# A change to a kernel

A Trainium2 kernel in raw Bass. Each change is traced through the code before it is run; then its result is given, and at the end why.

## The inputs

From the reference program:

~~~python
D_MODEL = 1024
BATCH = 1
SEQ = 256
DEPTH = 1
CHUNK = 64
N_META = 16
POOL_WIDTH = 512
POOL_WINDOWS = (2, 4, 8, 16)
POOL_GROUPS = len(POOL_WINDOWS)
POOL_GROUP_DIM = POOL_WIDTH // POOL_GROUPS
POOL_OUT_DIM = D_MODEL // POOL_GROUPS
CONV_WIDTH = 512
CONV_KERNEL = 31
N_BRANCHES = 2
IN_COLS = POOL_WIDTH + 2 * CONV_WIDTH + N_BRANCHES * D_MODEL
N_EXPERTS = 32
TOP_K = 4
D_EXPERT = D_MODEL
SWIGLU_LIMIT = 7.0
SWIGLU_ALPHA = 1.702
MOE_BLOCK = 256
RMS_EPS = 1e-5
LN_EPS = 1e-5
kernel_name = "hybrid_pool_conformerconv_moe_block"
_drawn_inputs = setup_inputs
def setup_inputs(seed: int = 0) -> dict:
    key = jax.random.key(seed)
    ks = jax.random.split(key, 24)
    f32 = jnp.float32
    n = lambda k, s, sc: jax.random.normal(k, s, f32) * sc
    L_ = DEPTH
    return {
        "x": n(ks[0], (BATCH, SEQ, D_MODEL), 1.0),
        "meta_tokens": n(ks[1], (N_META, D_MODEL), 1.0),
        "norm_mix_g": 1.0 + n(ks[2], (L_, D_MODEL), 0.05),
        "w_in": n(ks[3], (L_, D_MODEL, IN_COLS), D_MODEL ** -0.5),
        "b_in": n(ks[4], (L_, IN_COLS), 0.02),
        "w_pool_grp": n(ks[5], (L_, POOL_GROUPS, POOL_GROUP_DIM, POOL_OUT_DIM), POOL_GROUP_DIM ** -0.5),
        "pool_scale": 1.0 + n(ks[6], (L_, D_MODEL), 0.1),
        "w_dwconv": n(ks[7], (L_, CONV_KERNEL, CONV_WIDTH), CONV_KERNEL ** -0.5),
        "b_dwconv": n(ks[8], (L_, CONV_WIDTH), 0.02),
        "conv_ln_g": 1.0 + n(ks[9], (L_, CONV_WIDTH), 0.05),
        "conv_ln_b": n(ks[10], (L_, CONV_WIDTH), 0.02),
        "w_pw2": n(ks[11], (L_, CONV_WIDTH, D_MODEL), CONV_WIDTH ** -0.5),
        "b_pw2": n(ks[12], (L_, D_MODEL), 0.02),
        "w_out": n(ks[13], (L_, D_MODEL, D_MODEL), D_MODEL ** -0.5),
        "norm_ffn_g": 1.0 + n(ks[14], (L_, D_MODEL), 0.05),
        "router_w": n(ks[15], (L_, D_MODEL, N_EXPERTS), D_MODEL ** -0.5),
        "router_b": n(ks[16], (L_, N_EXPERTS), 0.01),
        "w_gate_up": n(ks[17], (L_, N_EXPERTS, D_MODEL, 2 * D_EXPERT), D_MODEL ** -0.5),
        "b_gate_up": n(ks[18], (L_, N_EXPERTS, 2 * D_EXPERT), 0.02),
        "w_down": n(ks[19], (L_, N_EXPERTS, D_EXPERT, D_MODEL), D_EXPERT ** -0.5),
        "b_down": n(ks[20], (L_, N_EXPERTS, D_MODEL), 0.02),
        "norm_final_g": 1.0 + n(ks[21], (D_MODEL,), 0.05),
    }
def setup_inputs(seed=0):
    import zlib
    import numpy as np
    out = dict(_drawn_inputs(seed))
    spreads = {}
    factors = {'b_gate_up': 5.768, 'b_down': 6.568}
    for name, (base, spread) in spreads.items():
        noise = np.random.default_rng([zlib.crc32(name.encode()), seed]).standard_normal(out[name].shape)
        drawn = base * np.exp(spread * noise) if base else spread * noise
        out[name] = __import__('jax').numpy.asarray(drawn.astype(out[name].dtype))
    for name, factor in factors.items():
        out[name] = (out[name] * factor).astype(out[name].dtype)
    return out
~~~

## The kernel

This version passes the check below. Parts that the changes do not touch are left out, as marked.

~~~python
from contextlib import ExitStack
import concourse.bass as bass
from concourse import mybir
ALU = mybir.AluOpType
ACT = mybir.ActivationFunctionType
F32 = mybir.dt.float32
I32 = mybir.dt.int32
U32 = mybir.dt.uint32
AX_X = mybir.AxisListType.X
P = 128
RMS_EPS = 1e-5
LN_EPS = 1e-5
SWIGLU_LIMIT = 7.0
SWIGLU_ALPHA = 1.702
TOP_K = 4
POOL_WINDOWS = (2, 4, 8, 16)
SLOTS = 64
def block_kernel(nc, x, meta_tokens, norm_mix_g, w_in, b_in, w_pool_grp, pool_scale, w_dwconv, b_dwconv,
                 conv_ln_g, conv_ln_b, w_pw2, b_pw2, w_out, norm_ffn_g, router_w, router_b, w_gate_up,
                 b_gate_up, w_down, b_down, norm_final_g, out):
    SEQ, D = x.shape[1], x.shape[2]
    META = meta_tokens.shape[0]
    L = SEQ + META
    CW = w_dwconv.shape[2]
    TAPS = w_dwconv.shape[1]
    E = router_w.shape[2]
    F = w_down.shape[2]
    KC = D // P
    FC = F // P
    CC = CW // P
    TT = SEQ // P
    PAIRS = E // 2
    PAD = TAPS - 1 - META
    LP = L + PAD
    assert (KC, FC, CC, TT, E) == (8, 8, 4, 2, 32) and PAD >= 0
    with ExitStack() as ctx:
        def sb(name, shape, dt=F32):
            return ctx.enter_context(nc.sbuf_tensor(name, shape, dt))
        def sem(name):
            return ctx.enter_context(nc.semaphore(name))
        gu_ring = sb("gu_ring", [P, 16, 2 * F])
        dn_ring = sb("dn_ring", [P, 4, 2 * D])
        h = sb("h", [P, TT, D])
        hs = sb("hs", [P, TT, D])
# ... lines 45 to 50 left out
        spread = sb("spread", [P, 2, SEQ])
# ... lines 52 to 54 left out
        ident = sb("ident", [P, P])
        iota = sb("iota", [P, 2 * SLOTS])
        ss = sb("ss", [P, 8])
        rstd = sb("rstd", [P, 8])
# ... lines 59 to 68 left out
        ps = ctx.enter_context(nc.psum_tensor("ps", [P, 8, 512], F32))
        weighf = weigh[:, :, :, :, :].rearrange("p a b c d -> p (a b c d)")
        ones = weighf[:, 0:P]
# ... lines 72 to 77 left out
        junk_ffn = work[:, :, :].rearrange("p a b -> p (a b)")
        dnf = dn_ring[:, :, :].rearrange("p a b -> p (a b)")
        cut = [0]
        def take(a, b):
            o = cut[0]
            cut[0] += a * b
            assert cut[0] <= 8 * D
            return dnf[:, o:o + a * b].rearrange("p (a b) -> p a b", b=b)
# ... lines 86 to 88 left out
        wpool = take(CC, 256)
        conv = take(CC, SEQ)
        sumA = take(CC, L)
        sq = sumA[:, :, :].rearrange("p a b -> p (a b)")[:, 0:CC * SEQ].rearrange("p (a b) -> p a b", b=SEQ)
        cvsig = uT[:, :, :].rearrange("p a b -> p (a b)")[:, 0:CC * SEQ].rearrange("p (a b) -> p a b", b=SEQ)
        hT = xnT[:, :, 0:SEQ]
        rw = take(KC, E)
        chosen = take(TT * TOP_K, E).rearrange("p (t k) e -> p t k e", t=TT)
        lgT = sig[:, 0:SEQ]
        lnr = spread[:, 0, :]
        workf = work[:, :, :].rearrange("p a b -> p (a b)")
        gtsig = workf[:, 0:3 * L].rearrange("p (a b) -> p a b", b=L)
        sumB = workf[:, 0:3 * L].rearrange("p (a b) -> p a b", b=L)
        gasig = acts[:, :, :].rearrange("p a b -> p (a b)").rearrange("p (a b) -> p a b", b=SEQ)
        stage = acts[:, 0, 0:2 * P].rearrange("p (a b) -> p a b", b=P)
        gbsig = hs[:, :, :].rearrange("p a b -> p (a b)").rearrange("p (a b) -> p a b", b=SEQ)
        mixf = mix[:, :, :].rearrange("p a b -> p (a b)")
        meta = mixf[0:META, 0:D]
        junk = mixf[:, D:2 * D]
        rows = {}
        n = 0
        for name, ap in (("b_in", b_in), ("b_dw", b_dwconv), ("ln_g", conv_ln_g), ("ln_b", conv_ln_b),
                         ("b_pw2", b_pw2), ("scale", pool_scale), ("g_mix", norm_mix_g), ("g_ffn", norm_ffn_g)):
            k = ap.shape[1] // P
            rows[name] = (n, k, ap)
            n += k
        assert n <= P and TAPS * CC <= P
        ON_ACT = ("b_in", "g_mix", "b_dw", "ln_g")
        ON_SP = ("ln_b", "b_pw2", "scale", "g_ffn")
        def col(name, m, k=1):
            o = rows[name][0] + m
            return par[:, 0, o:o + k]
        def tap(k, c):
            return par[:, 1, k * CC + c:k * CC + c + 1]
        def wide(ap, k, w):
            return ap.unsqueeze(2).to_broadcast([P, k, w])
        def bank(b, a, w):
            return ps[:, b, 0:a * w].rearrange("p (a w) -> p a w", w=w)
        BLOCKS = [("v", CW, 12), ("gt", 2 * CW, 14), ("u", 0, 0), ("gA", 3 * CW, 2), ("gA", 3 * CW + 512, 4),
                  ("gB", 3 * CW + D, 6), ("gB", 3 * CW + D + 512, 8)]
        def win_block(i):
            s = BLOCKS[i][2]
            return gu_ring[:, s:s + 2, :].rearrange("p a b -> p (a b)").rearrange("p (k n) -> p k n", n=512)
        pw2_sb = gu_ring[:, 10:12, :].rearrange("p a b -> p (a b)").rearrange("p (c n) -> p c n", n=D)
        wout_sb = gu_ring[:, 12:16, :].rearrange("p a b -> p (a b)").rearrange("p (c n) -> p c n", n=D)
        gfin = workf
        outb = gu_ring[:, 1:3, 0:D]
        junk2 = gu_ring[:, 3, 0:D]
        x_in = [sem(f"x_in{t}") for t in range(TT)]
        meta_in = sem("meta_in")
        stage_clear = sem("stage_clear")
        stage_in = sem("stage_in")
        wpool_in = sem("wpool_in")
        router_in = sem("router_in")
        win_in = [sem(f"win_in{i}") for i in range(8)]
        pw2_in = sem("pw2_in")
        wout_in = sem("wout_in")
        consts_a = sem("consts_a")
        consts_made = sem("consts_made")
        squared = sem("squared")
        meaned = sem("meaned")
        rooted = sem("rooted")
        inverted = sem("inverted")
        scaled = sem("scaled")
        x_turned = sem("x_turned")
        par_turned = sem("par_turned")
        par_ready = sem("par_ready")
        xnT_ready = sem("xnT_ready")
        pads_made = sem("pads_made")
        proj_done = sem("proj_done")
        proj_read = sem("proj_read")
        glu_ready = sem("glu_ready")
        conv_step = sem("conv_step")
# ... lines 162 to 224 left out
        gfin_in = sem("gfin_in")
        out_ready = sem("out_ready")
        stored = sem("stored")
        AHEAD = (11, 9, 7, 5, 3, 1)
        NP = 28
        STEPS = PAIRS + 2 * E
        block = ctx.enter_context(nc.Block())
        @block.sync
        def _(sp):
            for t in range(TT):
                sp.dma_start(h[:, t, :], x[0, t * P:(t + 1) * P, :]).then_inc(x_in[t], 16)
            sp.dma_start(meta, meta_tokens).then_inc(meta_in, 16)
            sp.wait_ge(stage_clear, 1)
            for name in ON_SP:
# ... lines 239 to 242 left out
            def load_block(i, j, part):
                c0 = BLOCKS[i][1]
                w = 512 // part
                for q in range(part):
                    sp.dma_start(win_block(i)[:, :, q * w:(q + 1) * w],
                                 w_in[0, :, c0 + q * w:c0 + (q + 1) * w].rearrange("(k p) n -> p k n", p=P)
                                 ).then_inc(win_in[j + q], 16)
# ... lines 250 to 259 left out
            def load_gu(e, j):
                k = j % KC
                sp.dma_start(gu_ring[:, j, :], w_gate_up[0, e, k * P:(k + 1) * P, :]).then_inc(gu_in[j], 16)
            def load_dn(e, f):
                sp.dma_start(dn_ring[:, f, :].rearrange("p (j n) -> p j n", j=2),
                             w_down[0, e, 2 * f * P:2 * (f + 1) * P, :].rearrange("(j p) n -> p j n", p=P)
                             ).then_inc(dn_in[f], 16)
            def load_bias(e, i):
                sp.dma_start(bias[0:4, i, :], b_gate_up[0, e, :].rearrange("(r c) -> r c", c=512)
                             ).then_inc(bias_in[i], 16)
                sp.dma_start(bias[4:6, i, :], b_down[0, e, :].rearrange("(r c) -> r c", c=512)
                             ).then_inc(bias_in[i], 16)
# ... lines 272 to 287 left out
            def load_gu_of(e, i, n, k):
                sp.wait_ge(gu_used, 16 * (n - 1) + i * KC + k + 1)
                load_gu(e, i * KC + k)
            def load_bias_of(e, i, n):
                sp.wait_ge(dn_used, 8 * (n - 1) + 4 * i + 1)
                load_bias(e, i)
            def load_dn_of(e, i, n):
                for f in range(4):
                    sp.wait_ge(dn_used, 8 * n + 4 * (i - 1) + f + 1)
                    load_dn(e, f)
            def load_step(n, ahead=0):
                for j in range(2 * KC):
                    if j == ahead:
                        load_dn_of(2 * n - 1, 1, n - 1)
                    load_gu_of(2 * n + j // KC, j // KC, n, j % KC)
                    if j == max(KC - 1, ahead - 1):
                        load_bias_of(2 * n, 0, n)
                load_bias_of(2 * n + 1, 1, n)
                load_dn_of(2 * n, 0, n)
            for n, ahead in enumerate(AHEAD, 1):
                load_step(n, ahead)
            with sp.Fori(1 + len(AHEAD), PAIRS) as n:
# ... lines 310 to 315 left out
                    with sp.Fori(0, E) as e:
                        n = PAIRS + E * r + e
                        for i in range(2):
                            for k in range(KC):
                                load_gu_of(e, i, n, k)
                            load_bias_of(e, i, n)
                        load_dn_of(e, 0, n)
                        load_dn_of(e, 1, n)
                sp.wait_ge(act_ready, 2 * STEPS)
            sp.wait_ge(act_ready, 2 * PAIRS)
            sp.dma_start(gfin, norm_final_g.partition_broadcast(P)).then_inc(gfin_in, 16)
            for t in range(TT):
                sp.wait_ge(out_ready, t + 1)
                sp.dma_start(out[0, t * P:(t + 1) * P, :], outb[:, t, :]).then_inc(stored, 16)
            sp.wait_ge(stored, 16 * TT)
        @block.gpsimd
        def _(pool):
            nc.gpsimd.memset(ident[:], 0.0).then_inc(consts_a, 1)
            nc.gpsimd.memset(ones[:], 1.0).then_inc(consts_a, 1)
            nc.gpsimd.memset(seg[:, :, :], 0.0).then_inc(consts_a, 1)
            pool.wait_ge(consts_a, 1)
            nc.gpsimd.affine_select(out=ident[:], in_=ident[:], compare_op=ALU.not_equal, fill=1.0, base=0,
                                    pattern=[[-1, P]], channel_multiplier=1).then_inc(consts_made, 1)
            pool.wait_ge(consts_a, 3)
            nc.gpsimd.affine_select(out=seg[:, :, :], in_=seg[:, :, :], compare_op=ALU.not_equal, fill=1.0, base=0,
                                    pattern=[[-1, 6], [0, SLOTS]], channel_multiplier=1).then_inc(consts_made, 1)
            nc.gpsimd.affine_select(out=earlier[:], in_=ones[:], compare_op=ALU.is_gt, fill=0.0, base=0,
                                    pattern=[[1, P]], channel_multiplier=-1).then_inc(consts_made, 1)
            nc.gpsimd.iota(iota[:], pattern=[[1, 2 * SLOTS]], base=0, channel_multiplier=0,
                           allow_small_or_imprecise_dtypes=True).then_inc(consts_made, 1)
            pool.wait_ge(proj_read, 12)
            pool.wait_ge(glu_ready, 4)
            src, dst = uT, sumA
            for lv in range(4):
                w = 1 << lv
                if lv:
                    pool.wait_ge(pool_step, lv)
                so, do = (1 if lv == 2 else 0), (1 if lv in (1, 3) else 0)
                so = 1 if lv in (2,) else 0
                lo = 2 * w - 1
                nc.gpsimd.tensor_tensor(dst[:, lv - do:CC - do, lo:L], src[:, lv - so:CC - so, lo:L],
                                        src[:, lv - so:CC - so, lo - w:L - w], ALU.add).then_inc(pool_step, 1)
                src, dst = (sumA, sumB) if lv % 2 == 0 else (sumB, sumA)
            pool.wait_ge(pool_step, 4)
            for g, w in enumerate(POOL_WINDOWS):
                s = (sumA[:, g, META:L] if g % 2 == 0 else sumB[:, g - 1, META:L])
                nc.gpsimd.tensor_scalar(s, s, 1.0 / w, None, ALU.mult).then_inc(pool_step, 1)
            for g in range(CC):
                s = (sumA[:, g, META:L] if g % 2 == 0 else sumB[:, g - 1, META:L])
                pool.wait_ge(pool_step, 5 + g)
                nc.gpsimd.tensor_tensor(uT[:, g, META:L], s, uT[:, g, META:L], ALU.subtract).then_inc(pooled, 1)
            for m in range(KC):
                pool.wait_ge(proj_read, 12 + m + 1)
                pool.wait_ge(ya_ready, m + 1)
                nc.gpsimd.tensor_tensor(mix[:, m, :], mix[:, m, :], gasig[:, m % 4, :], ALU.mult
                                        ).then_inc(ya_gated, 1)
        @block.scalar
        def _(act):
            act.wait_ge(stage_clear, 1)
            for name in ON_ACT:
                r0, k, ap = rows[name]
                act.dma_start(stage[r0:r0 + k, 0, :], ap.rearrange("o (r c) -> (o r) c", c=P)).then_inc(stage_in, 16)
            def root(i, k, rows_=P):
                act.wait_ge(meaned, k)
                nc.scalar.activation(ss[0:rows_, i:i + 1], ss[0:rows_, i:i + 1], ACT.Sqrt).then_inc(rooted, 1)
            for i in range(TT + 1):
                root(i, i + 1, P if i < TT else META)
            def evacuate(n, dst, func, name, m, w=SEQ):
                act.wait_ge(proj_done, n + 1)
                nc.scalar.activation(dst, ps[:, n % 4, 0:w], func, bias=col("b_in", m)).then_inc(proj_read, 1)
            act.wait_ge(par_ready, 1)
            for c in range(CC):
                evacuate(c, glu[:, c, PAD:LP], ACT.Identity, "b_in", CC + c, L)
            for c in range(CC):
                if c == 3:
                    act.wait_ge(glu_ready, 1)
                evacuate(4 + c, gtsig[:, c % 3, :], ACT.Sigmoid, "b_in", 2 * CC + c, L)
            for c in range(CC):
                evacuate(8 + c, uT[:, c, :], ACT.Identity, "b_in", c, L)
            for m in range(4):
                evacuate(12 + m, gasig[:, m, :], ACT.Sigmoid, "b_in", 3 * CC + m)
            for m in range(KC):
                act.wait_ge(pool_done, 2 * (m // 2) + 2)
                nc.scalar.activation(mix[:, m, :], ps[:, 4 + m // 2, (m % 2) * SEQ:(m % 2 + 1) * SEQ], ACT.Copy,
                                     scale=col("scale", m)).then_inc(ya_ready, 1)
            for m in range(4, KC):
                act.wait_ge(ya_gated, m - 3)
                evacuate(12 + m, gasig[:, m % 4, :], ACT.Sigmoid, "b_in", 3 * CC + m)
            for m in range(KC):
                evacuate(20 + m, gbsig[:, m, :], ACT.Sigmoid, "b_in", 3 * CC + KC + m)
                if m == 0:
                    act.wait_ge(centred, 1)
                    act.wait_ge(pooled, 4)
                    nc.scalar.activation(sq, conv, ACT.Square).then_inc(ln_squared, 1)
                if m == 2:
                    act.wait_ge(var_ready, 1)
                    nc.scalar.activation(lnr, lnr, ACT.Sqrt).then_inc(dev_ready, 1)
                if m == 4:
                    act.wait_ge(normed, 1)
                    for c in range(CC):
                        nc.scalar.activation(conv[:, c, :], conv[:, c, :], ACT.Identity, bias=col("ln_b", c),
                                             scale=col("ln_g", c)).then_inc(affine_done, 1)
                    act.wait_ge(affine_done, CC)
                    nc.scalar.activation(cvsig, conv, ACT.Sigmoid).then_inc(cvsig_ready, 1)
            for t in range(TT):
                root(3 + t, TT + 1 + t + 1)
            for t in range(TT):
                act.wait_ge(negmax_ready, t + 1)
                nc.scalar.activation(expl[:, t, :], logits[:, t, :], ACT.Exp, bias=negmax[:, t:t + 1]
                                     ).then_inc(exp_ready, 1)
            def step(n):
                act.wait_ge(turned, n + 1)
                nc.scalar.activation(spread[:, :, :], bank(6, 2, SEQ), ACT.Copy).then_inc(spread_ready, 1)
                for i in range(2):
                    act.wait_ge(clamped, 4 * n + 2 * i + 1)
                    nc.scalar.activation(sig[:, :], work[:, 0, :], ACT.Sigmoid, scale=SWIGLU_ALPHA
                                         ).then_inc(sig_ready, 1)
                    act.wait_ge(act_turned, 2 * n + i + 1)
                    nc.scalar.activation(actT[:, i, :, :], bank(4 + i, FC // 2, P), ACT.Copy).then_inc(actT_ready, 1)
                for i in range(2):
                    act.wait_ge(dn_used, 8 * n + 4 * (i + 1))
                    nc.scalar.activation(acts[:, i, :], ps[:, 6 + i, :], ACT.Copy).then_inc(y_ready, 1)
            with act.Fori(0, PAIRS) as n:
                step(n)
            act.wait_ge(h_added, 4 * PAIRS + 4)
            act.wait_ge(flag_ready, 1)
            over = act.value_load(flag[0:1, 0:1], min_val=0, max_val=1)
            with act.If(over):
                with act.Fori(PAIRS, STEPS) as n:
                    step(n)
                act.wait_ge(h_added, 4 * STEPS + 4)
            for t in range(TT):
                root(5 + t, 2 * TT + 1 + t + 1)
        @block.vector
        def _(dve):
            nc.vector.memset(stage, 0.0).then_inc(stage_clear, 1)
            nc.vector.memset(glu[:, :, 0:PAD], 0.0).then_inc(pads_made, 1)
            def mean(i, k, src, scratch, rows_=P):
                if k > 1:
                    dve.wait_ge(squared, k - 1)
                nc.vector.scalar_tensor_tensor(scratch, src, 1.0, src, ALU.mult, ALU.mult,
                                               accum_out=ss[0:rows_, i:i + 1]).then_inc(squared, 1)
                dve.wait_ge(squared, k)
                nc.vector.tensor_scalar(ss[0:rows_, i:i + 1], ss[0:rows_, i:i + 1], 1.0 / D, RMS_EPS, ALU.mult,
                                        ALU.add).then_inc(meaned, 1)
            def invert(i, k, rows_=P):
                dve.wait_ge(rooted, k)
                nc.vector.reciprocal(rstd[0:rows_, i:i + 1], ss[0:rows_, i:i + 1]).then_inc(inverted, 1)
                dve.wait_ge(inverted, k)
            tiles = [(P, h[:, t, :], hs[:, t, :], x_in[t]) for t in range(TT)] + [(META, meta, meta, meta_in)]
            def norm_in(i):
                n, src, dst, _ = tiles[i]
                invert(i, i + 1, n)
                nc.vector.tensor_scalar(dst, src, rstd[0:n, i:i + 1], None, ALU.mult).then_inc(scaled, 1)
            for i, (n, src, _, loaded) in enumerate(tiles):
                dve.wait_ge(loaded, 16)
                mean(i, i + 1, src, junk[0:n, :], n)
                if i:
                    norm_in(i - 1)
            norm_in(TT)
            dve.wait_ge(par_turned, 1)
            nc.vector.tensor_copy(par[:, :, :], bank(2, 2, P)).then_inc(par_ready, 1)
            dve.wait_ge(par_ready, 1)
            for q in range(2 * TT):
                t, hf = q // 2, q % 2
                dve.wait_ge(x_turned, q + 1)
                nc.vector.tensor_tensor(xnT[:, 4 * hf:4 * hf + 4, META + t * P:META + (t + 1) * P], bank(4 + q, 4, P),
                                        wide(col("g_mix", 4 * hf, 4), 4, P), ALU.mult).then_inc(xnT_ready, 1)
            dve.wait_ge(x_turned, 2 * TT + 1)
            nc.vector.tensor_tensor(xnT[:, :, 0:META], bank(0, KC, META), wide(col("g_mix", 0, KC), KC, META),
                                    ALU.mult).then_inc(xnT_ready, 1)
            for c in range(CC):
                dve.wait_ge(proj_read, 4 + c + 1)
                nc.vector.tensor_tensor(glu[:, c, PAD:LP], glu[:, c, PAD:LP], gtsig[:, c % 3, :], ALU.mult
                                        ).then_inc(glu_ready, 1)
            dve.wait_ge(pads_made, 1)
            dve.wait_ge(glu_ready, 4)
            for k in range(TAPS):
                for c in range(CC):
                    if k == 0:
                        ins = nc.vector.tensor_scalar(conv[:, c, :], glu[:, c, 0:SEQ], tap(0, c), col("b_dw", c),
                                                      ALU.mult, ALU.add)
                    else:
                        dve.wait_ge(conv_step, CC * (k - 1) + c + 1)
# ... lines 500 to 503 left out
            nc.vector.scalar_tensor_tensor(conv, ps[:, 4, 0:SEQ].unsqueeze(1).to_broadcast([P, CC, SEQ]), -1.0 / CW,
                                           conv, ALU.mult, ALU.add).then_inc(centred, 1)
            dve.wait_ge(var_summed, 1)
            nc.vector.tensor_scalar(lnr, ps[:, 5, 0:SEQ], 1.0 / CW, LN_EPS, ALU.mult, ALU.add
# ... lines 508 to 510 left out
            dve.wait_ge(lnr_ready, 1)
            nc.vector.tensor_tensor(conv, conv, lnr.unsqueeze(1).to_broadcast([P, CC, SEQ]), ALU.mult
                                    ).then_inc(normed, 1)
            dve.wait_ge(cvsig_ready, 1)
            nc.vector.tensor_tensor(conv, conv, cvsig, ALU.mult).then_inc(silu_ready, 1)
            dve.wait_ge(proj_read, NP)
            dve.wait_ge(ya_gated, KC)
            for q in range(KC // 2):
                dve.wait_ge(pw2_done, q + 1)
                for m in (2 * q, 2 * q + 1):
                    nc.vector.scalar_tensor_tensor(gbsig[:, m, :], ps[:, 4 + q, (m % 2) * SEQ:(m % 2 + 1) * SEQ],
                                                   col("b_pw2", m), gbsig[:, m, :], ALU.add, ALU.mult
                                                   ).then_inc(yb_gated, 1)
                dve.wait_ge(yb_gated, 2 * q + 2)
                nc.vector.tensor_tensor(mix[:, 2 * q:2 * q + 2, :], mix[:, 2 * q:2 * q + 2, :],
                                        gbsig[:, 2 * q:2 * q + 2, :], ALU.add).then_inc(mix_ready, 1)
            def turn_gain(t):
                for hf in range(2):
                    dve.wait_ge(hs_turned, 2 * t + hf + 1)
                    nc.vector.tensor_tensor(hT[:, 4 * hf:4 * hf + 4, t * P:(t + 1) * P], bank(4 + 2 * t + hf, 4, P),
                                            wide(col("g_ffn", 4 * hf, 4), 4, P), ALU.mult).then_inc(hT_ready, 1)
            def norm_ffn(t):
                dve.wait_ge(h_added, 2 * t + 2)
                mean(3 + t, TT + 2 + t, h[:, t, :], junk_ffn)
                invert(3 + t, TT + 2 + t)
            def scale_ffn(t):
                nc.vector.tensor_scalar(hs[:, t, :], h[:, t, :], rstd[:, 3 + t:4 + t], None, ALU.mult
                                        ).then_inc(scaled, 1)
            for t in range(TT):
                for hf in range(2):
                    dve.wait_ge(wout_done, 2 * t + hf + 1)
                    nc.vector.tensor_tensor(h[:, t, hf * 512:(hf + 1) * 512], h[:, t, hf * 512:(hf + 1) * 512],
                                            ps[:, 2 * t + hf, :], ALU.add).then_inc(h_added, 1)
                if t == 0:
                    norm_ffn(0)
                    scale_ffn(0)
# ... lines 547 to 549 left out
            dve.wait_ge(logits_done, 1)
            nc.vector.tensor_copy(lgT, ps[:, 0, 0:SEQ]).then_inc(groups_ready, 1)
            dve.wait_ge(logits_turned, 1)
            nc.vector.tensor_reduce(logits, ps[:, 1, 0:TT * P].rearrange("p (t g e) -> p t e g", t=TT, g=4), AX_X,
# ... lines 554 to 583 left out
            for t in range(TT):
                dve.wait_ge(exp_ready, t + 1)
                nc.vector.scalar_tensor_tensor(expl[:, t, :], expl[:, t, :], 1.0, chosen[:, t, TOP_K - 1, :],
                                               ALU.mult, ALU.mult, accum_out=esum[:, t:t + 1]).then_inc(esum_ready, 1)
            dve.wait_ge(esum_ready, TT)
            nc.vector.reciprocal(erec[:, :], esum[:, :]).then_inc(erec_ready, 1)
# ... lines 590 to 595 left out
            for t in range(TT):
                nc.vector.scalar_tensor_tensor(place[:, t, 0:E], ps[:, 2, t * E:(t + 1) * E], 1.0,
                                               chosen[:, t, TOP_K - 1, :], ALU.add, ALU.mult).then_inc(place_a, 1)
            dve.wait_ge(place_a, TT)
            nc.vector.tensor_scalar(place[:, :, 0:E], place[:, :, 0:E], -1.0, None, ALU.add).then_inc(place_ready, 1)
            dve.wait_ge(gates_ready, TT)
            dve.wait_ge(place_ready, 1)
            dve.wait_ge(scaled, 2 * TT + 1)
            iota_pair = iota[:, 0:SLOTS].unsqueeze(1).unsqueeze(1).to_broadcast([P, TT, 2, SLOTS])
            iota_one = iota[:, :].unsqueeze(1).to_broadcast([P, TT, 2 * SLOTS])
            def select_pair(n, e, first=False):
# ... lines 607 to 616 left out
                for t in range(TT):
                    nc.vector.tensor_tensor(
                        weigh[:, t, :, :, :],
                        pick[:, t, :].rearrange("p (i s) -> p i s", i=2).unsqueeze(2).to_broadcast([P, 2, 2, SLOTS]),
                        gates[:, t, bass.ds(e, 2)].unsqueeze(2).unsqueeze(3).to_broadcast([P, 2, 2, SLOTS]),
                        ALU.mult).then_inc(weigh_made, 1)
            def select_one(n, e):
                dve.wait_ge(gathered, 2 * n)
# ... lines 625 to 629 left out
                for t in range(TT):
                    nc.vector.tensor_tensor(
                        weigh[:, t, :, :, :],
                        pick[:, t, :].rearrange("p (i s) -> p i s", i=2).unsqueeze(2).to_broadcast([P, 2, 2, SLOTS]),
                        gates[:, t, bass.ds(e, 1)].unsqueeze(2).unsqueeze(3).to_broadcast([P, 2, 2, SLOTS]),
                        ALU.mult).then_inc(weigh_made, 1)
            def gather_gain(n):
                for q in range(2):
                    dve.wait_ge(gathered, 2 * n + q + 1)
                    nc.vector.tensor_tensor(xg[:, 4 * q:4 * q + 4, :], bank(4 + q, 4, P),
                                            wide(col("g_ffn", 4 * q, 4), 4, P), ALU.mult).then_inc(xg_ready, 1)
            def swiglu(n, i):
                dve.wait_ge(gu_used, 16 * n + 8 * (i + 1))
                if i:
                    dve.wait_ge(act_ready, 2 * n + i)
                nc.vector.tensor_scalar(work[:, 0, :], ps[:, 2 * i, :], SWIGLU_LIMIT, None, ALU.min
                                        ).then_inc(clamped, 1)
                nc.vector.tensor_scalar(work[:, 1, :], ps[:, 2 * i + 1, :], SWIGLU_LIMIT, -SWIGLU_LIMIT, ALU.min,
                                        ALU.max).then_inc(clamped, 1)
                dve.wait_ge(sig_ready, 2 * n + i + 1)
                nc.vector.tensor_tensor(sig[:, :], work[:, 0, :], sig[:, :], ALU.mult).then_inc(gated, 1)
                dve.wait_ge(gated, 2 * n + i + 1)
                dve.wait_ge(clamped, 4 * n + 2 * i + 2)
                nc.vector.scalar_tensor_tensor(acts[:, i, :], work[:, 1, :], 1.0, sig[:, :], ALU.add, ALU.mult
                                               ).then_inc(act_ready, 1)
            def add_outputs(n):
                for q in range(4):
                    t, hf = q // 2, q % 2
                    dve.wait_ge(scattered, 4 * n + q + 1)
                    if q == 0:
                        dve.wait_ge(h_added, 4 * n + 4)
                    nc.vector.tensor_tensor(h[:, t, hf * 512:(hf + 1) * 512], h[:, t, hf * 512:(hf + 1) * 512],
                                            ps[:, q, :], ALU.add).then_inc(h_added, 1)
# ... lines 663 to 665 left out
            dve.wait_ge(most_ready, 1)
            nc.vector.tensor_scalar(flag[:, :], most[:, :], float(SLOTS), None, ALU.is_gt).then_inc(flag_ready, 1)
            with dve.Fori(0, PAIRS - 1) as n:
                gather_gain(n)
# ... lines 670 to 680 left out
            with dve.If(over):
                for r in range(2):
                    nc.vector.tensor_scalar(place[:, :, :], place[:, :, :], -float(SLOTS * (r + 1)), None, ALU.add
                                            ).then_inc(place_moved, 1)
                    dve.wait_ge(place_moved, r + 1)
                    with dve.Fori(0, E) as e:
                        n = PAIRS + r * E + e
                        select_one(n, e)
                        gather_gain(n)
                        swiglu(n, 0)
                        swiglu(n, 1)
                        add_outputs(n)
                dve.wait_ge(h_added, 4 * STEPS + 4)
            for t in range(TT):
                mean(5 + t, 2 * TT + 1 + t + 1, h[:, t, :], junk2)
                invert(5 + t, 2 * TT + 1 + t + 1)
                if t == 0:
                    dve.wait_ge(gfin_in, 16)
                nc.vector.scalar_tensor_tensor(outb[:, t, :], h[:, t, :], rstd[:, 5 + t:6 + t], gfin,
                                               ALU.mult, ALU.mult).then_inc(out_ready, 1)
        @block.tensor
        def _(pe):
            mm = nc.tensor.matmul
            pe.wait_ge(consts_made, 1)
            pe.wait_ge(stage_in, 16 * (len(rows) + 1))
            for i in range(2):
                ins = nc.tensor.transpose(ps[:, 2, i * P:(i + 1) * P], stage[:, i, :], ident[:])
            ins.then_inc(par_turned, 1)
            for q in range(2 * TT):
                pe.wait_ge(scaled, q // 2 + 1)
                for i in range(4):
                    c = 4 * (q % 2) + i
                    ins = nc.tensor.transpose(ps[:, 4 + q, i * P:(i + 1) * P], hs[:, q // 2, c * P:(c + 1) * P],
                                              ident[:])
                ins.then_inc(x_turned, 1)
            pe.wait_ge(scaled, TT + 1)
            for c in range(KC):
                ins = nc.tensor.transpose(ps[:, 0, c * META:(c + 1) * META], meta[:, c * P:(c + 1) * P],
                                          ident[0:META, 0:META])
            ins.then_inc(x_turned, 1)
            pe.wait_ge(xnT_ready, 2 * TT + 1)
# ... lines 722 to 737 left out
            for m in range(KC):
                g = m // 2
                pe.wait_ge(pooled, g + 1)
                mm(ps[:, 4 + m // 2, (m % 2) * SEQ:(m % 2 + 1) * SEQ], wpool[:, g, (m % 2) * P:(m % 2 + 1) * P],
                   uT[:, g, META:L], start=True, stop=True).then_inc(pool_done, 1)
            for n in range(16, 21):
                project(n)
# ... lines 745 to 768 left out
            for t in range(TT):
                for m in range(KC):
                    if t == 0:
                        pe.wait_ge(mix_ready, m // 2 + 1)
                    for hf in range(2):
                        ins = mm(ps[:, 2 * t + hf, :], mix[:, m, t * P:(t + 1) * P],
                                 wout_sb[:, m, hf * 512:(hf + 1) * 512], start=m == 0, stop=m == KC - 1)
                        if m == KC - 1:
                            ins.then_inc(wout_done, 1)
            for q in range(2 * TT):
                pe.wait_ge(h_added, q + 1)
                for i in range(4):
                    c = 4 * (q % 2) + i
                    ins = nc.tensor.transpose(ps[:, 4 + q, i * P:(i + 1) * P], h[:, q // 2, c * P:(c + 1) * P],
                                              ident[:])
                ins.then_inc(hs_turned, 1)
            pe.wait_ge(router_in, 32)
            pe.wait_ge(hT_ready, 2 * TT)
            for k in range(KC):
                g = k % 4
                ins = mm(ps[g * E:(g + 1) * E, 0, 0:SEQ], rw[:, k, :], hT[:, k, :], start=k < 4, stop=k >= 4)
            ins.then_inc(logits_done, 1)
            pe.wait_ge(groups_ready, 1)
            for t in range(TT):
                ins = nc.tensor.transpose(ps[:, 1, t * P:(t + 1) * P], lgT[:, t * P:(t + 1) * P], ident[:])
            ins.then_inc(logits_turned, 1)
            pe.wait_ge(chosen_step, TT * TOP_K)
            last = chosen[:, :, TOP_K - 1, :]
            mm(ps[:, 2, 0:TT * E], earlier, last, start=True, stop=True)
            mm(ps[:, 2, E:TT * E], ones, last[:, 0, :], start=False, stop=True, skip_group_check=True
               ).then_inc(prefix_done, 1)
            for t in range(TT):
                ins = mm(ps[:, 3, 0:E], ones, last[:, t, :], start=t == 0, stop=t == TT - 1)
            ins.then_inc(counts_done, 1)
            def step(n):
                pe.wait_ge(pick_made, n + 1)
                for c in range(KC):
                    for t in range(TT):
                        ins = mm(ps[:, 4 + c // 4, (c % 4) * P:(c % 4 + 1) * P], hs[:, t, c * P:(c + 1) * P],
                                 pick[:, t, :], start=t == 0, stop=t == TT - 1)
                    if c % 4 == 3:
                        ins.then_inc(gathered, 1)
                def turn_weights():
                    pe.wait_ge(weigh_made, 2 * n + 2)
                    for i in range(2):
                        for t in range(TT):
                            ins = nc.tensor.transpose(ps[:, 6, i * SEQ + t * P:i * SEQ + (t + 1) * P],
                                                      weigh[:, t, i, :, :].rearrange("p a b -> p (a b)"), ident[:])
                    ins.then_inc(turned, 1)
                def turn_acts(i):
                    pe.wait_ge(act_ready, 2 * n + i + 1)
                    for b in range(FC // 2):
                        ins = nc.tensor.transpose(ps[:, 4 + i, b * P:(b + 1) * P], acts[:, i, b * P:(b + 1) * P],
                                                  ident[:])
                    ins.then_inc(act_turned, 1)
                def scatter(i):
                    pe.wait_ge(y_ready, 2 * n + i + 1)
                    for t in range(TT):
                        for hf in range(2):
                            ins = mm(ps[:, 2 * t + hf, :], spread[hf * SLOTS:(hf + 1) * SLOTS, i, t * P:(t + 1) * P],
                                     acts[hf * SLOTS:(hf + 1) * SLOTS, i, :], start=i == 0, stop=i == 1)
                            if i == 1:
                                ins.then_inc(scattered, 1)
                pe.wait_ge(h_added, 4 * n + 4)
                pe.wait_ge(most_ready, 1)
                for i in range(2):
                    for k in range(KC):
# ... lines 836 to 851 left out
                        if i == 0 and k == 3:
                            turn_weights()
                        if i == 1 and k == 3:
                            turn_acts(0)
                pe.wait_ge(spread_ready, n + 1)
                for i in range(2):
                    pe.wait_ge(actT_ready, 2 * n + i + 1)
                    for hf in range(2):
                        mm(ps[hf * SLOTS:(hf + 1) * SLOTS, 6 + i, :], seg[:, 4 + hf, :], bias[:, i, :],
                           start=True, stop=False)
                    for f in range(4):
                        pe.wait_ge(dn_in[f], 32 * n + 16 * (i + 1))
                        for j in range(2):
                            c = 2 * f + j
                            for hf in range(2):
                                ins = mm(ps[hf * SLOTS:(hf + 1) * SLOTS, 6 + i, :],
                                         actT[:, i, c % 4, (c // 4) * SLOTS:(c // 4 + 1) * SLOTS],
                                         dn_ring[:, f, j * D + hf * 512:j * D + (hf + 1) * 512],
                                         start=False, stop=c == FC - 1)
                        ins.then_inc(dn_used, 1)
                        if i == 0 and f == 2:
                            turn_acts(1)
                        if i == 1 and f == 2:
                            scatter(0)
                scatter(1)
            with pe.Fori(0, PAIRS) as n:
                step(n)
            pe.wait_ge(flag_ready, 1)
            over = pe.value_load(flag[0:1, 0:1], min_val=0, max_val=1)
            with pe.If(over):
                with pe.Fori(PAIRS, STEPS) as n:
                    step(n)
_INS = ["x", "meta_tokens", "norm_mix_g", "w_in", "b_in", "w_pool_grp", "pool_scale", "w_dwconv", "b_dwconv",
        "conv_ln_g", "conv_ln_b", "w_pw2", "b_pw2", "w_out", "norm_ffn_g", "router_w", "router_b", "w_gate_up",
        "b_gate_up", "w_down", "b_down", "norm_final_g"]
def kernel(**inputs):
# ... lines 888 to 893 left out
    for name in _INS:
        a = _np.ascontiguousarray(inputs[name])
        arrays[f"in_{name}"] = a
        args.append(nc.dram_tensor(f"in_{name}", a.shape, _mybir.dt.from_np(a.dtype), kind="ExternalInput").ap())
    args.append(nc.dram_tensor("out_0", inputs["x"].shape, _mybir.dt.float32, kind="ExternalOutput").ap())
# ... lines 899 to 902 left out
~~~

## The check

Each version is built for the chip and then run in the instruction-level simulator with its race detector on. The run must end, and the outputs must be finite and agree with the reference within bounds. A version can fail by a data race, a semaphore race, a deadlock, NaN or inf, wrong values, a read of memory that it has not written, or a refusal by the build. The simulator fills memory that was never written with NaN and refuses most reads of bytes that still belong to an earlier tile. The race detector takes semaphore waits and drains, with what follows from them, as order. Queue order serves between TensorE's matmuls and transposes, except in the row-tile case below; on another engine it does not order a compute instruction's write after an earlier compute instruction's read, whatever the distance. It also counts as data races, when nothing orders them, two engines on one PSUM bank and 32-partition quadrant, reads included; two matmuls from different row tiles of one tiling mode into one bank and quadrant; and two Pool instructions in which different Q7 cores both read or both write the same 16 partitions, the cores being counted from each operand's start partition. A wait on an engine's compute instruction covers its earlier compute instructions. Most reads of SBUF or PSUM bytes last written under another tensor's name are refused, padding included.

## Change 1, to the kernel above

~~~diff
--- before.py
+++ after.py
@@ -133,7 +133,6 @@
         wout_sb = gu_ring[:, 12:16, :].rearrange("p a b -> p (a b)").rearrange("p (c n) -> p c n", n=D)
         gfin = workf
         outb = gu_ring[:, 1:3, 0:D]
-        junk2 = gu_ring[:, 3, 0:D]
         x_in = [sem(f"x_in{t}") for t in range(TT)]
         meta_in = sem("meta_in")
         stage_clear = sem("stage_clear")
@@ -146,6 +145,7 @@
         consts_a = sem("consts_a")
         consts_made = sem("consts_made")
         squared = sem("squared")
+        squared_act = sem("squared_act")
         meaned = sem("meaned")
         rooted = sem("rooted")
         inverted = sem("inverted")
@@ -325,9 +325,11 @@
             sp.wait_ge(act_ready, 2 * PAIRS)
             sp.dma_start(gfin, norm_final_g.partition_broadcast(P)).then_inc(gfin_in, 16)
             for t in range(TT):
-                sp.wait_ge(out_ready, t + 1)
-                sp.dma_start(out[0, t * P:(t + 1) * P, :], outb[:, t, :]).then_inc(stored, 16)
-            sp.wait_ge(stored, 16 * TT)
+                for hf in range(2):
+                    cols = slice(hf * 512, (hf + 1) * 512)
+                    sp.wait_ge(out_ready, 2 * t + hf + 1)
+                    sp.dma_start(out[0, t * P:(t + 1) * P, cols], outb[:, t, cols]).then_inc(stored, 16)
+            sp.wait_ge(stored, 16 * 2 * TT)
         @block.gpsimd
         def _(pool):
             nc.gpsimd.memset(ident[:], 0.0).then_inc(consts_a, 1)
@@ -378,14 +380,25 @@
             def root(i, k, rows_=P):
                 act.wait_ge(meaned, k)
                 nc.scalar.activation(ss[0:rows_, i:i + 1], ss[0:rows_, i:i + 1], ACT.Sqrt).then_inc(rooted, 1)
-            for i in range(TT + 1):
-                root(i, i + 1, P if i < TT else META)
+            def square(i, k, src, scratch, rows_=P):
+                if k > 1:
+                    act.wait_ge(squared_act, k - 1)
+                nc.scalar.activation(scratch, src, ACT.Square, accum_out=ss[0:rows_, i:i + 1]
+                                     ).then_inc(squared_act, 1)
+            act.wait_ge(x_in[1], 16)
+            square(1, 1, h[:, 1, :], workf)
+            root(0, 1)
+            act.wait_ge(meta_in, 16)
+            square(TT, 2, meta, workf[0:META, :], META)
+            root(1, 2)
+            root(TT, 3, META)
             def evacuate(n, dst, func, name, m, w=SEQ):
                 act.wait_ge(proj_done, n + 1)
                 nc.scalar.activation(dst, ps[:, n % 4, 0:w], func, bias=col("b_in", m)).then_inc(proj_read, 1)
             act.wait_ge(par_ready, 1)
             for c in range(CC):
                 evacuate(c, glu[:, c, PAD:LP], ACT.Identity, "b_in", CC + c, L)
+            act.wait_ge(squared_act, 2)
             for c in range(CC):
                 if c == 3:
                     act.wait_ge(glu_ready, 1)
@@ -444,35 +457,39 @@
                 with act.Fori(PAIRS, STEPS) as n:
                     step(n)
                 act.wait_ge(h_added, 4 * STEPS + 4)
+            square(6, 3, h[:, 1, :], gu_ring[:, 4, 0:D])
             for t in range(TT):
                 root(5 + t, 2 * TT + 1 + t + 1)
         @block.vector
         def _(dve):
             nc.vector.memset(stage, 0.0).then_inc(stage_clear, 1)
             nc.vector.memset(glu[:, :, 0:PAD], 0.0).then_inc(pads_made, 1)
-            def mean(i, k, src, scratch, rows_=P):
+            def square(i, k, src, scratch):
                 if k > 1:
                     dve.wait_ge(squared, k - 1)
                 nc.vector.scalar_tensor_tensor(scratch, src, 1.0, src, ALU.mult, ALU.mult,
-                                               accum_out=ss[0:rows_, i:i + 1]).then_inc(squared, 1)
+                                               accum_out=ss[:, i:i + 1]).then_inc(squared, 1)
                 dve.wait_ge(squared, k)
+            def mean(i, rows_=P):
                 nc.vector.tensor_scalar(ss[0:rows_, i:i + 1], ss[0:rows_, i:i + 1], 1.0 / D, RMS_EPS, ALU.mult,
                                         ALU.add).then_inc(meaned, 1)
             def invert(i, k, rows_=P):
                 dve.wait_ge(rooted, k)
                 nc.vector.reciprocal(rstd[0:rows_, i:i + 1], ss[0:rows_, i:i + 1]).then_inc(inverted, 1)
                 dve.wait_ge(inverted, k)
-            tiles = [(P, h[:, t, :], hs[:, t, :], x_in[t]) for t in range(TT)] + [(META, meta, meta, meta_in)]
-            def norm_in(i):
-                n, src, dst, _ = tiles[i]
-                invert(i, i + 1, n)
-                nc.vector.tensor_scalar(dst, src, rstd[0:n, i:i + 1], None, ALU.mult).then_inc(scaled, 1)
-            for i, (n, src, _, loaded) in enumerate(tiles):
-                dve.wait_ge(loaded, 16)
-                mean(i, i + 1, src, junk[0:n, :], n)
-                if i:
-                    norm_in(i - 1)
-            norm_in(TT)
+            def norm_in(i, k, src, dst, rows_=P):
+                invert(i, k, rows_)
+                nc.vector.tensor_scalar(dst, src, rstd[0:rows_, i:i + 1], None, ALU.mult).then_inc(scaled, 1)
+            dve.wait_ge(x_in[0], 16)
+            square(0, 1, h[:, 0, :], junk)
+            mean(0)
+            norm_in(0, 1, h[:, 0, :], hs[:, 0, :])
+            dve.wait_ge(squared_act, 1)
+            mean(1)
+            norm_in(1, 2, h[:, 1, :], hs[:, 1, :])
+            dve.wait_ge(squared_act, 2)
+            mean(TT, META)
+            norm_in(TT, 3, meta, meta, META)
             dve.wait_ge(par_turned, 1)
             nc.vector.tensor_copy(par[:, :, :], bank(2, 2, P)).then_inc(par_ready, 1)
             dve.wait_ge(par_ready, 1)
@@ -531,7 +548,8 @@
                                             wide(col("g_ffn", 4 * hf, 4), 4, P), ALU.mult).then_inc(hT_ready, 1)
             def norm_ffn(t):
                 dve.wait_ge(h_added, 2 * t + 2)
-                mean(3 + t, TT + 2 + t, h[:, t, :], junk_ffn)
+                square(3 + t, 2 + t, h[:, t, :], junk_ffn)
+                mean(3 + t)
                 invert(3 + t, TT + 2 + t)
             def scale_ffn(t):
                 nc.vector.tensor_scalar(hs[:, t, :], h[:, t, :], rstd[:, 3 + t:4 + t], None, ALU.mult
@@ -691,16 +709,25 @@
                         swiglu(n, 1)
                         add_outputs(n)
                 dve.wait_ge(h_added, 4 * STEPS + 4)
-            for t in range(TT):
-                mean(5 + t, 2 * TT + 1 + t + 1, h[:, t, :], junk2)
-                invert(5 + t, 2 * TT + 1 + t + 1)
-                if t == 0:
-                    dve.wait_ge(gfin_in, 16)
-                nc.vector.scalar_tensor_tensor(outb[:, t, :], h[:, t, :], rstd[:, 5 + t:6 + t], gfin,
-                                               ALU.mult, ALU.mult).then_inc(out_ready, 1)
+            square(5, 4, h[:, 0, :], gu_ring[:, 3, 0:D])
+            mean(5)
+            dve.wait_ge(squared_act, 3)
+            mean(6)
+            dve.wait_ge(gfin_in, 16)
+            for t in range(TT):
+                invert(5 + t, 2 * TT + 2 + t)
+                for hf in range(2):
+                    cols = slice(hf * 512, (hf + 1) * 512)
+                    nc.vector.scalar_tensor_tensor(outb[:, t, cols], h[:, t, cols], rstd[:, 5 + t:6 + t],
+                                                   gfin[:, cols], ALU.mult, ALU.mult).then_inc(out_ready, 1)
         @block.tensor
         def _(pe):
             mm = nc.tensor.matmul
+            def stay_awake(count, src):
+                for _ in range(count):
+                    mm(ps[:, 3, 0:P], src, src, start=True, stop=True)
+            pe.wait_ge(consts_a, 2)
+            stay_awake(20, ones)
             pe.wait_ge(consts_made, 1)
             pe.wait_ge(stage_in, 16 * (len(rows) + 1))
             for i in range(2):
@@ -792,11 +819,13 @@
             for t in range(TT):
                 ins = nc.tensor.transpose(ps[:, 1, t * P:(t + 1) * P], lgT[:, t * P:(t + 1) * P], ident[:])
             ins.then_inc(logits_turned, 1)
+            stay_awake(8, ident[:])
             pe.wait_ge(chosen_step, TT * TOP_K)
             last = chosen[:, :, TOP_K - 1, :]
             mm(ps[:, 2, 0:TT * E], earlier, last, start=True, stop=True)
             mm(ps[:, 2, E:TT * E], ones, last[:, 0, :], start=False, stop=True, skip_group_check=True
                ).then_inc(prefix_done, 1)
+            stay_awake(4, ident[:])
             for t in range(TT):
                 ins = mm(ps[:, 3, 0:E], ones, last[:, t, :], start=t == 0, stop=t == TT - 1)
             ins.then_inc(counts_done, 1)
@@ -871,7 +900,7 @@
                         ins.then_inc(dn_used, 1)
                         if i == 0 and f == 2:
                             turn_acts(1)
-                        if i == 1 and f == 2:
+                        if i == 1 and f == 0:
                             scatter(0)
                 scatter(1)
             with pe.Fori(0, PAIRS) as n:
~~~

### Trace

1. Hunks in order.
 - `junk2` dropped, `squared_act` added.
 - SP output: four half-row stores on `out_ready` 1..4, `stored` 64.
 - ACT: a `square` helper for h[:,1] and meta with scratch `workf`, roots interleaved, `squared_act` ≥ 2 before `gtsig`.
 - ACT tail: `square(6, 3, ...)` into gu_ring slot 4.
 - DVE: `square` and `mean` split, head unrolled, `norm_ffn` renumbered, tail split in halves.
 - PE: `stay_awake` 20, 8 and 4 times into bank 3.
 - PE: `scatter(0)` moves from f == 2 to f == 0.

2. Head, can ACT and DVE wait on each other? ACT: x_in[1], square(1), root(0) on `meaned` 1, meta_in, square meta, root(1) on `meaned` 2, root(2) on `meaned` 3. DVE: x_in[0], square(0), mean(0) giving `meaned` 1, invert on `rooted` 1, `squared_act` 1, mean(1) giving 2, invert on `rooted` 2, `squared_act` 2, mean(2) giving 3, invert on `rooted` 3. DVE reaches `meaned` 2 after only root(0) and square(1), both before ACT's wait for 2. `meaned` 3 needs root(1), which precedes root(2). SP issues x and meta before its `stage_clear` wait, which DVE's first memset raises. No cycle.

3. Removed waits: DVE no longer waits x_in[1] or meta_in, yet norm_in reads h[:,1] and rewrites meta in place. Is the DMA ordered before it? ACT waits each to 16, squares, and increments `squared_act`; DVE waits 1 and then 2. The DMA order follows through ACT, and ACT's read of meta is also finished before DVE overwrites it.

4. Scratch `workf`: [P, 2, 512] flattens to 1024 = D columns, matching h[:,1,:] and the [16, 1024] meta slice. The second square waits `squared_act` ≥ 1, so the overwrite is ordered. `gtsig` is written by ACT after `act.wait_ge(squared_act, 2)`. Pool's `sumB` writes columns 0..815 after `proj_read` 12, later on ACT. `junk_ffn` on DVE covers columns 816..1023 too, last written by ACT's squares; DVE waited `squared_act` 2. Could a persistent constant live in work? `junk_ffn` already overwrites all of work before `earlier` is used, and `gtsig` overwrites most of it before that. The old content is not needed.

5. Operands of the ACT square: SBUF fp32 in and out, accumulator into ss[0:rows, i]. The Trainium skill's ScalarE page allows an accumulator output, summed along the free dimension. Its rows are 128 or 16, and mean(TT, META) reads only 16. Each ss column has one writer at a time: the accumulator, DVE's scale, ACT's root, DVE's reciprocal read, with a semaphore at each hand-over.

6. Counts. `squared`: 1, then square(3+t, 2+t) gives 2 and 3, then 4 at the tail; waits k−1 are 1, 2, 3. `meaned`: 3, 5, 7. `rooted` waits by invert: TT+2+t = 4, 5; the tail 2·TT+2+t = 6, 7. ACT's roots ask `meaned` 4, 5, 6, 7. `inverted` advances with the same numbers. The second call of norm_ffn is in the left-out lines 547 to 549; its signature is unchanged.

7. ACT tail. Is h[:,1] final when square(6) reads it? `act.wait_ge(h_added, 4 * PAIRS + 4)` is 68, the whole total without overflow; inside the If it is 4·80+4 = 324. Slot 4 of gu_ring: its DMA was waited by PE, PE's read precedes the `scattered` increments, DVE's add follows them, and `h_added` reaches ACT. SP's lines 310 to 315 are left out, but the printed loads in the overflow loop are all consumed by steps below STEPS. DVE uses slots 1, 2 for `outb` and 3 for scratch, so slot 4 is ACT's alone. square(6) waits `squared_act` ≥ 2, already true.

8. Tail liveness: DVE square(5), mean(5) gives `meaned` 6, then waits `squared_act` 3, which ACT raises before root(5). mean(6) gives 7, then `gfin_in`. SP posts gfin after `act_ready` 32, or 160 with overflow, where work's last readers are done; ACT's new scratch is not work, so it cannot damage gfin. No cycle.

9. Output halves: t=0 raises `out_ready` 1, 2; t=1 raises 3, 4. SP waits 2t+hf+1 = 1, 2, 3, 4 and stores columns 0..511, 512..1023. All increments come from DVE, so none is interchangeable with another engine's. Only the full 64 of `stored` is waited.

10. First `stay_awake(20, ones)`: `pe.wait_ge(consts_a, 2)`. Pool increments for ident, ones, seg. Could ident and seg meet 2 before ones? They come from one engine, and the stated check lets a wait on an instruction cover its earlier ones; the second increment is that of ones. `ones` is 128 columns of weigh, fully memset. Pool's `affine_select` only reads it. Bank 3 has no other user until project; PE order holds those writes, and ACT reads only after `proj_done`.

11. `stay_awake(8, ident[:])` after `logits_turned`: bank 3 last held the t=1, hf=1 out-projection. PE already waited `h_added` 4 (q=3), so DVE's read is done. DVE meanwhile reads bank 1. The four calls after `prefix_done` also write bank 3 while DVE may read bank 2. The counts matmul follows on PE with start at t == 0, replacing columns 0..31, and DVE's count read needs `counts_done`. Full 128-row operands mean no row-tile pair. ident was ready by `consts_made` 1.

12. `scatter(0)` at i=1, f=0. Needs `y_ready` 2n+1. ACT raises it after `dn_used` 8n+4, which i=0, f=3 supplies, and after its second actT copy, which needs `act_turned` 2n+2 from i=0, f=2. n=0: need 4, count is 5. n=7: 60 against 61. n=15: 124 against 125. No deadlock.

13. Does the earlier scatter overwrite banks 0..3 still being read? DVE's swiglu(n,1) reads banks 2 and 3 before `act_ready` 2n+2; PE waited that in turn_acts(1) at i=0, f=2. acts[:,0] was turned before ACT overwrote it: ACT waited `act_turned` 2n+1. spread is guarded by `spread_ready`. The down group is open in bank 7, away from banks 0..3. Row tile 0 writes banks 0 and 2, row tile 64 writes 1 and 3, so no bank is shared. Lines 836 to 851 are left out, but their PE order relative to scatter is kept.

14. Weighing: no fault found. The riskiest access is the advanced scatter into banks 2 and 3, closed by `pe.wait_ge(act_ready, 2 * n + i + 1)` in turn_acts(1); next is ACT's workf scratch, closed by the two `squared_act` waits. The forecast is that the version passes, with a small remainder for the left-out lines.

Verdict before the run: it passes the check (chance of passing: 90 in 100).

### Result

The version passed the check.

## Why change 1 passed

A near version failed with a data race:

~~~text
RaceCondition: Single-core race (core 0)
WRITE(gu_ring) without proper synchronization with prior op WRITE(gu_ring) which is Activation instruction #5, but this WRITE is only synchronized with Activation instructions through #0. The current op is SDMA packets on HWDGE queue of SP (qSPDynamicHW) engines 0,1,2,3,4,5,6,7,8,9,10,11,12,13,14,15 (#10 on engine 0).
Prior Instruction I-960 : ACT Activation wait:S[x_in1]>=16 out=[dt.float32@gu_ring_set+30720:[[32768, 128], [1, 1024]], dt.float32@ss_set+1:[[8, 128], [1, 1]]] in=[dt.float32@h_set+1024:[[2048, 128], [1, 1024]], 0, 1, 0] func=ActivationFunctionType.Square  update:S[squared_act]++1
[cut]
~~~

From that version to this one (the hunks that bear on the fault; 4 others are left out):

~~~diff
--- before.py
+++ after.py
@@ -106,5 +106,4 @@
         meta = mixf[0:META, 0:D]
         junk = mixf[:, D:2 * D]
-        act_junk = spread[:, :, :].rearrange("p a b -> p (a b)")[:, 0:D] if 2 * SEQ >= D else gu_ring[:, 15, 0:D]
         rows = {}
         n = 0
@@ -388,8 +387,8 @@
                                      ).then_inc(squared_act, 1)
             act.wait_ge(x_in[1], 16)
-            square(1, 1, h[:, 1, :], act_junk)
+            square(1, 1, h[:, 1, :], workf)
             root(0, 1)
             act.wait_ge(meta_in, 16)
-            square(TT, 2, meta, act_junk[0:META, :], META)
+            square(TT, 2, meta, workf[0:META, :], META)
             root(1, 2)
             root(TT, 3, META)
@@ -400,4 +399,5 @@
             for c in range(CC):
                 evacuate(c, glu[:, c, PAD:LP], ACT.Identity, "b_in", CC + c, L)
+            act.wait_ge(squared_act, 2)
             for c in range(CC):
                 if c == 3:
~~~

The head's square scratch is the easiest place to break. The near version chose `act_junk` by `2 * SEQ >= D`. Since 512 is below 1024, it fell to `gu_ring[:, 15, 0:D]`. The message confirms this: ACT's I-960 writes `gu_ring_set+30720`, which is 15 × 2048, after `S[x_in1]>=16`, with func Square.

SP fills that ring with DMAs. The conflicting DMA is likely the "gt" block of `BLOCKS`, slots 14 and 15. It was synchronized with ACT instructions only through #0, not through #5, so nothing ordered the two writes. The deciding rule comes from the message and the stated check: two writes to the same bytes by different engines need order from semaphore waits and drains, with what follows from them.

This version squares into `workf`, which no printed early load writes. Writers of it that come later include:
- ACT's `gtsig` follows `act.wait_ge(squared_act, 2)`.
- Pool's `sumB` follows `pool.wait_ge(proj_read, 12)`, increments that ACT makes after the squares.
- SP's `gfin` load follows `act_ready`.

The second square overwrites the first only after `squared_act` 1. `gu_ring` serves as ACT scratch only at the tail, in slot 4, after `h_added` 68 or 324, when the printed expert loads have been consumed.

On a chip. No chip run of this version is shown, and a pass in the simulator leaves that open.

The trace in hindsight. The forecast was right. Step 4 decided it: it took the new scratch `workf` through its next writers and closed each with a wait. Recounted values agree: `squared` waits 1, 2, 3; `h_added` 68 and 324; `stored` 64; `dn_used` 4 against 5, 60 against 61, 124 against 125. Step 14 ranked the advanced scatter first and the scratch second; the near run shows that the scratch is where a neighbouring version failed. Step 6 leaned on left-out lines for the second `norm_ffn` call, step 7 for the overflow loads, and step 13 for the PE order. The pass settles the doubts of steps 6 and 13 for this checker's inputs. It does not show that the overflow branch ran, so the doubt of step 7 about the overflow loads stays open.

To carry over. When a change gives an engine a new scratch area, evaluate any conditional that picks the buffer with real sizes. Then list every DMA and engine that writes those bytes next, and find the wait that orders each after the scratch write.
